# A change to a kernel

A Trainium2 kernel in raw Bass. Each change is traced through the code before it is run; then its result is given, and at the end why.

## The inputs

From the reference program:

~~~python
D_MODEL = 1024
BATCH = 1
SEQ = 256
DEPTH = 2
N_A_LAYERS = DEPTH // 2
N_B_LAYERS = DEPTH - N_A_LAYERS
HEAD_DIM = 64
RWKV_HEADS = D_MODEL // HEAD_DIM
DECAY_LORA = 64
AAA_LORA = 64
GATE_LORA = 160
ATTN_HEADS = D_MODEL // HEAD_DIM
KV_HEADS = 4
GROUP = ATTN_HEADS // KV_HEADS
WINDOW = 128
BLOCK = 128
D_FF = 2816
CONV_WIDTH = 3
RMS_EPS = 1e-6
GN_EPS = 64e-5
NEG_INF = -1e30
N_MIXERS = 2
CHUNK = 128
GMLP_WIDTH = 2 * D_MODEL
GMLP_GROUPS = 8
GMLP_GROUP_DIM = GMLP_WIDTH // GMLP_GROUPS
FOX_HEAD_DIM = 64
FOX_HEADS = D_MODEL // FOX_HEAD_DIM
FOX_WIDTH = FOX_HEADS * FOX_HEAD_DIM
Q_BLOCK = 128
D_FF_2 = 4 * D_MODEL
N_GMLP = (DEPTH + 1) // 2
N_FOX = DEPTH // 2
LN_EPS = 1e-5
_drawn_inputs = setup_inputs
def setup_inputs(seed=0):
    out = dict(first_inputs(seed))
    for name, value in second_inputs(seed + 1).items():
        if name != "x":
            out[name + "_2"] = value
    return out
def setup_inputs(seed=0):
    import zlib
    import numpy as np
    out = dict(_drawn_inputs(seed))
    spreads = {}
    factors = {'w_decay1': 8.0,
     'w_decay2': 8.0,
     'sinks': 5.565,
     'conv_b': 3.408,
     'gmlp_ln_g_2': 8.0,
     'gmlp_ln_b_2': 8.0,
     'fox_q_g_2': 30.947,
     'fox_k_g_2': 33.54,
     'mix_norm_g_2': 5.824,
     'mlp_norm_g_2': 3.805}
    for name, (base, spread) in spreads.items():
        noise = np.random.default_rng([zlib.crc32(name.encode()), seed]).standard_normal(out[name].shape)
        drawn = base * np.exp(spread * noise) if base else spread * noise
        out[name] = __import__('jax').numpy.asarray(drawn.astype(out[name].dtype))
    for name, factor in factors.items():
        out[name] = (out[name] * factor).astype(out[name].dtype)
    return out
~~~

## The kernel

This version passes the check below. Parts that the changes do not touch are left out, as marked.

~~~python
from contextlib import ExitStack
import concourse.bass as bass
from concourse import mybir
ACT = mybir.ActivationFunctionType
ALU = mybir.AluOpType
F32 = mybir.dt.float32
F32R = mybir.dt.float32r
AXX = mybir.AxisListType.X
P = 128
T = 256
NT = T // P
D = 1024
# ... lines 13 to 21 left out
RAW, RING = 6, 3
# ... lines 23 to 36 left out
def weight_stream(A):
    slots, at = [], {}
# ... lines 39 to 43 left out
        at[name] = len(slots)
# ... lines 45 to 61 left out
    phase("kept", [("KEPT",), ("KEPT",)])
# ... lines 63 to 98 left out
def build(nc, A, out):
    slots, at = weight_stream(A)
    special = [n for n, s in enumerate(slots) if s[0] in ("L1A", "L1G", "L2", "G2", "KEPT")]
    def unit0(n):
        return 2 * (n - sum(s < n for s in special))
# ... lines 104 to 106 left out
    with ExitStack() as ctx:
        def sb(name, shape, dt=F32):
            return ctx.enter_context(nc.sbuf_tensor(name, shape, dt))
        def sem(name):
            return ctx.enter_context(nc.semaphore(name))
        x_sb = sb("x_sb", [P, NT, D])
        xs = sb("xs", [P, NT, D])
        raw = sb("raw", [P, RAW, 2048])
        uhi = sb("uhi", [P, RING, 1024], F32R)
        ulo = sb("ulo", [P, RING, 1024], F32R)
# ... lines 117 to 166 left out
        gate_kept = raw[:, at["kept"] % RAW, :].rearrange("p (n c) -> p n c", c=D)
        bonus_kept = raw[:, (at["kept"] + 1) % RAW, :].rearrange("p (n c) -> p n c", c=D)
# ... lines 169 to 175 left out
        def core_at(g):
            return raw[:, :, :].rearrange("p r c -> p (r c)"), 2048 * ((at["v"] + 2 * g) % RAW)
# ... lines 178 to 188 left out
        def core_kept(n, g, name):
# ... lines 190 to 192 left out
            r = S(S_W + 512 * (g + 1), 512) if name == "TT" else                 raw[:, (at["v"] + 2 * g + 1) % RAW, 1536:2048]
            return r.rearrange("p (j u t) -> p j u t", u=2, t=HD)
        def core_u(n):
            return S(S_X + 1024 * n, 1024).rearrange("p (c j i) -> p c j i", c=2, i=HD)
        def core_tok(n, k):
            return S(S_X + 2048 + 2048 * n + 1024 * k, 1024)
        CORE_MM = {"a2": (("AdT", "Ad"),), "a4": (("A2T", "A2"), ("A2T", "Y0")), "a8": (("A4", "A4T"), ("A4T", "Y1")),
                   "x": (("A8T", "Y2"),), "l": (("AoT", "Xn"),), "lz": (("LT", "Z"),),
                   "lw": (("LT", "Z1"),), "z2": (("LT", "Z2"),)}
        TURNED = (0, 0, 4, 0, 4, 4, 0, 0)
        O_SPLITS = [("a2", 0, 1), ("a4", 0, 0), ("a8", 0, 0), ("a8", 0, 1)]
        CORE_NEED = {"a4": ["a2"], "a8": ["a4"], "x": ["a8"], "l": ["x", "sb"], "lz": ["l"], "lw": ["lz"], "z2": ["lw"],
                     "rv": ["sk"], "yk": ["sk"]}
        CORE_TI = {"a4": "a2", "a8": "a4", "lz": "x"}
        CORE_BANKS = {"rs": 1, "u": 1, "sv": 1, "bonus": 1, "kn": 1, "y": 0, "ys": 0, "yk": 0, "a2": 1, "x": 1, "l": 1, "lz": 1, "lw": 1, "z2": 1}
        ti_stages = [st for st in stages if st[0] in ("a2", "a4", "x")]
        ring_bank, ring_use, ring_total, held = {}, {}, [0] * 8, []
        ring_last = [-8, -7, -6, -5, -12, -11, -10, -9]
        for k, st in enumerate(stages):
            if st[0] == "st":
                n = stage_no[("sv", st[1], st[2])]
                ring_bank[k], ring_use[k] = ring_bank[n], ring_use[n]
                held.remove(ring_bank[k][0])
                continue
            free = range(8)
            if k < stage_no[("bonus", 0, 0)] or k > stage_no[("yk", 1, 0)]:
                free = range(4, 8)
            elif k > stage_no[("yk", 0, 0)]:
                free = range(2, 8)
            free = [b for b in free if b not in held and (b >= 4 or st[0] != "sv")]
            ring_bank[k] = sorted(free, key=lambda b: ring_last[b])[0:CORE_BANKS.get(st[0], 2)]
            if st[0] == "sv":
                held.append(ring_bank[k][0])
            ring_use[k] = []
            for b in ring_bank[k]:
                ring_last[b] = k
                ring_total[b] += 1
                ring_use[k].append(ring_total[b])
        head_cols = xs[:, 0, 0:T].rearrange("p (f c) -> p f c", c=32)
        head_rows = xs[:, 1, :].rearrange("p (f c) -> p f c", c=P)
        k_squares = gb[:, 0:2, :].rearrange("p g (f t) -> p (g f) t", t=T)
        def swa_kz(g, u):
            return S(W_KZ).rearrange("p (g u t) -> p g u t", u=2, t=T)[:, g, u, :]
        def fox_z(off):
            return S(off, 4096).rearrange("p (f u t) -> p f u t", u=2, t=T)
        def att_P(h):
            return S(AT_S + 384 * (h % 3), 384)
        def att_PT(h):
            return S(AT_PT + 384 * (h % 2), 384)
        def hid(buf, k):
            return buf[:, 2 * k:2 * k + 2, :]
        def ffn_buf(q):
            return 2 if q == NP1 - 1 else q % 2
# ... lines 246 to 251 stand in the diff
        consts_in = sem("consts_in")
        gb_in = [sem(f"gb_in{i}") for i in range(3)]
        built = sem("built")
        heads_built = sem("heads_built")
        pool_step = sem("pool_step")
        vec_ps = sem("vec_ps")
        vec_done = sem("vec_done")
        x_ready = sem("x_ready")
        x_tok = sem("x_tok")
        half_ps = sem("half_ps")
        x_part = sem("x_part")
        xsq_done = sem("xsq_done")
        xroot_done = sem("xroot_done")
        xscale_done = sem("xscale_done")
        spread_ps = sem("spread_ps")
        spread_done = sem("spread_done")
        scaled_done = sem("scaled_done")
        sq_done = sem("sq_done")
        rms_done = sem("rms_done")
        xs_done = sem("xs_done")
        tr_done = sem("tr_done")
        hT_done = sem("hT_done")
        xhi_done = sem("xhi_done")
        xlo_done = sem("xlo_done")
        hsq_done = sem("hsq_done")
        heps_done = sem("heps_done")
        hrms_done = sem("hrms_done")
        lora2_ps = sem("lora2_ps")
        lora2a_ps = sem("lora2a_ps")
        gpart_done = sem("gpart_done")
        proj_done = sem("proj_done")
        xx_done = sem("xx_done")
        lw_done = sem("lw_done")
        bon_done = sem("bon_done")
        mix_done = sem("mix_done")
        mixhi_done = sem("mixhi_done")
        mixlo_done = sem("mixlo_done")
        lora_ps = sem("lora_ps")
        lora_done = sem("lora_done")
        v_done = sem("v_done")
        rhi_done = sem("rhi_done")
        rlo_done = sem("rlo_done")
        rmix_done = sem("rmix_done")
        ksum_done = sem("ksum_done")
        knorm_done = sem("knorm_done")
        krecip_done = sem("krecip_done")
        omka_done = sem("omka_done")
        dd_done = sem("dd_done")
        ee_done = sem("ee_done")
        ops_done = sem("ops_done")
        core_ps = sem("core_ps")
        moved = [sem(f"moved{b}") for b in range(8)]
# ... lines 304 to 369 left out
        def slot_of(m):
            return unit_slot[m]
# ... lines 372 to 377 left out
        def landed_at(n):
            return 16 * sum(n_dmas(k) for k in range(n % RAW, n + 1, RAW))
        def kind(n):
            return "D" if slots[n][0] in ("D", "DK") else "U"
        def raw_unit(n, j):
            r = raw[:, n % RAW, :]
            if n in O_EARLY:
                r = S((S_X, S_MB)[O_EARLY.index(n)])
            if kind(n) == "D":
                return r[:, 1024 * j:1024 * j + 1024]
            return r.rearrange("p (k c) -> p k c", c=256)[:, :, 128 * j:128 * j + 128]
        O_AHEAD = [unit0(at["o"]) + RING, unit0(at["o"]) + RING + 1]
        EXTRA_FROM = {"ffn0": unit0(at["ffn0"]) + 1, "gd": unit0(at["gd"]) + 3, "fo": unit0(at["fo"]) + 5}
        EXTRA_TO = {"ffn0": unit0(at["gv"]) + 4, "gd": unit0(at["fk"]) + 4, "fo": len(unit_slot)}
        LAST_EXTRA = (unit0(at["ao"]), unit0(at["ffn1"]))
        GD_THIRD = unit0(at["gd"]) + 11
        def home(m):
            if m in O_AHEAD:
                return ("ahead", O_AHEAD.index(m))
            r = m % 6
            zone = [k for k in EXTRA_FROM if EXTRA_FROM[k] <= m < EXTRA_TO[k]]
            if r < 3 or not zone:
                return ("ring", m % RING)
            if r == 5 and (LAST_EXTRA[0] <= m < LAST_EXTRA[1] or zone[0] == "gd" and m < GD_THIRD):
                return ("ring", m % RING)
            return ("extra", r - 3)
        HOME = [home(m) for m in range(len(unit_slot))]
        BEFORE = [max([k for k in range(m) if HOME[k] == HOME[m]], default=None) for m in range(len(unit_slot))]
        def ring_of(m):
            kind_, e = HOME[m]
            if kind_ == "ring":
                return uhi[:, e, :], ulo[:, e, :]
            if kind_ == "extra":
                return more[:, e, 0, :], more[:, e, 1, :]
            return [b[:, 4 * e:4 * e + 4, :].rearrange("p f t -> p (f t)") for b in (xm_hi, xm_lo)]
        def extra_free(act, m):
            if m == EXTRA_FROM["ffn0"]:
                act.wait_ge(y_done, 4)
                act.wait_ge(lo_done, unit0(at["o"]) + 4)
            if m == LAST_EXTRA[1] + 1:
                act.wait_ge(att_on, 4)
            if m == EXTRA_FROM["gd"]:
                act.wait_ge(vln_done, 2)
            if m == GD_THIRD:
                act.wait_ge(prod_done, 2 * NP1 + 4)
            if m == EXTRA_FROM["fo"]:
                act.wait_ge(att_on, 8)
        def ring_unit(buf, m, n):
            r = ring_of(m)[0 if buf is uhi else 1]
            return r if kind(n) == "D" else r.rearrange("p (k c) -> p k c", c=128)
        def split_hi(act, m, i=None):
            if m >= len(unit_slot):
                return
            n, j = slot_of(m)
            k, u = (0, 0) if i is None else (16 * i, 12 * i)
            if n in O_EARLY:
                act.wait_ge(o_in[O_EARLY.index(n)], 16)
            else:
                act.wait_ge(landed[n % RAW], k + landed_at(n))
            if i is None:
                extra_free(act, m)
                if BEFORE[m] is not None:
                    act.wait_ge(unit_done, BEFORE[m] + 1)
# ... lines 441 to 448 stand in the diff
            dve.wait_ge(hi_done, u + m + 1)
            nc.vector.tensor_tensor(ring_unit(ulo, m, n), raw_unit(n, j),
                                    ring_unit(uhi, m, n).bitcast(F32), ALU.subtract).then_inc(lo_done, 1)
        FFN_TAIL = ((8, ((56, 57), (57, 58), (58, 60))), (9, ((60, 61), (61, 62), (62, 64))),
                    (10, ((64, 65), (65, 66), (66, 70))))
        MLP_TAIL = ((12, (54, 58)), (13, (58, 60)), (14, (60, 62)), (15, (62, 68)))
        def split_all(split, eng, m0, units):
            for k in range(*units):
                split(eng, m0 + k)
            return m0 + units[1]
        def mm(o, l, r, start, stop):
            return nc.tensor.matmul(o, l, r, start=start, stop=stop, skip_group_check=True)
# ... lines 461 to 466 stand in the diff
                mm(o, wh, mlo[:, k, :], False, False)
                last = mm(o, wl, mhi[:, k, :], False, k == NF - 1)
            return last.then_inc(unit_done, 1)
        def u_unit_wide(pe, m, o):
            pe.wait_ge(lo_done, m + 1)
            for k in range(NF):
                wh, wl = (b[:, 128 * k:128 * k + 128] for b in ring_of(m))
                mm(o, wh, xn[:, k, :, :].rearrange("p h t -> p (h t)"), k == 0, k == NF - 1)
                last = mm(o[:, 0:T], wl, xn_hi[:, k, :], False, k == NF - 1)
            return last.then_inc(unit_done, 1)
        def u_units_first(pe, m, outs, mhi, mlo, n0, hi_split, lo_split, halfway=None, low_outs=None):
            low_outs = low_outs or outs
            w = [[b.rearrange("p (k c) -> p k c", c=128) for b in ring_of(m + j)] for j in range(2)]
            for k in range(NF):
                if k == NF // 2 and halfway is not None:
                    halfway()
                pe.wait_ge(hi_split, n0 + k + 1)
                if k == 0:
                    pe.wait_ge(lo_done, m + 1)
                mm(outs[0], w[0][0][:, k, :], mhi[:, k, :], k == 0, False)
                mm(outs[0], w[0][1][:, k, :], mhi[:, k, :], False, False)
                if k == 0:
                    pe.wait_ge(hi_done, m + 2)
                mm(outs[1], w[1][0][:, k, :], mhi[:, k, :], low_outs is not outs and k == 0, False)
                if halfway is not None:
                    if k == 0:
                        pe.wait_ge(lo_done, m + 2)
                    mm(outs[1], w[1][1][:, k, :], mhi[:, k, :], False, False)
            if halfway is None:
                pe.wait_ge(lo_done, m + 2)
                for k in range(NF):
                    mm(outs[1], w[1][1][:, k, :], mhi[:, k, :], False, False)
            for j in range(2):
                for k in range(NF):
                    if j == 0:
                        pe.wait_ge(lo_split, n0 + k + 1)
                    last = mm(low_outs[j], w[j][0][:, k, :], mlo[:, k, :], False, k == NF - 1)
                last.then_inc(unit_done, 1)
# ... lines 505 to 510 stand in the diff
            for tok in range(NT):
                t = slice(P * tok, P * tok + P)
                for half in range(2):
                    c = slice(512 * half, 512 * half + 512)
                    if tok == 1 and half == 1 and n is not None:
                        pe.wait_ge(x_ready, n)
                    mm(acc(tok, half, base), lhi[:, t], wh[:, c], first, False)
                    mm(acc(tok, half, base), lhi[:, t], wl[:, c], False, False)
                if n0 is None:
                    for half in range(2):
                        c = slice(512 * half, 512 * half + 512)
                        last = mm(acc(tok, half, base), llo[:, t], wh[:, c], False, final)
            if n0 is not None:
                pe.wait_ge(xlo_done, n0)
                for tok in range(NT):
                    t = slice(P * tok, P * tok + P)
                    for half in range(2):
                        c = slice(512 * half, 512 * half + 512)
                        last = mm(acc(tok, half, base), llo[:, t], wh[:, c], False, final)
            return last.then_inc(unit_done, 1)
        XS_PIECES = [(0, 0), (0, 2), (1, 0), (1, 1), (1, 2)]
        def d_last_pair(pe, m, lhi, llo, base=0, beside=None):
            def products(tok, j, half, final):
                t, c = slice(P * tok, P * tok + P), slice(512 * half, 512 * half + 512)
                wh, wl = (b[:, c] for b in ring_of(m + j))
                mm(acc(tok, half, base), lhi[:, j, t], wh, False, False)
                mm(acc(tok, half, base), lhi[:, j, t], wl, False, False)
                return mm(acc(tok, half, base), llo[:, j, t], wh, False, final)
            for half in range(2):
                for j in range(2):
                    if half == 0:
                        pe.wait_ge(lo_done, m + j + 1)
                    last = products(0, j, half, j == 1)
                last.then_inc(half_ps, 1)
            for half in range(2):
                last = products(1, 0, half, False)
            last.then_inc(unit_done, 1)
            for half in range(2):
                if half and beside is not None:
                    beside()
                products(1, 1, half, True).then_inc((half_ps, unit_done)[half], 1)
        def d_gemm(pe, name, lhi, llo, nk=NF, base=0, before=None, by_token=False, n0=None, beside=None, n=None):
            m0 = unit0(at[name])
            for k in range(nk - 2 if by_token else nk):
                if before is not None:
                    before(k)
                d_unit(pe, m0 + k, lhi[:, k, :], llo[:, k, :], k == 0, k == nk - 1, base=base,
                       n0=None if n0 is None else n0 + k + 1, n=n if k == 0 else None)
            if by_token:
                if before is not None:
                    before(nk - 2)
                d_last_pair(pe, m0 + nk - 2, lhi[:, nk - 2:nk, :], llo[:, nk - 2:nk, :], base, beside)
        block = ctx.enter_context(nc.Block())
        @block.sync
        def _(sp):
            for n in range(NT):
                sp.dma_start(x_sb[:, n, :], A["x"][0][P * n:P * n + P, :]).then_inc(x_in[n], 16)
            def load(n, i=None):
                s = slots[n]
                if s[0] == "KEPT":
                    return
                if n >= RAW:
                    o = n - RAW
                    if o in special:
                        sp.wait_ge(*[(lora_ps, 2), (lora2_ps, 4), (lora_ps, 4), (gate_ps, 2), (y_done, 4),
                                      (y_done, 4)][special.index(o)])
                        if slots[o][0] == "L2":
# ... lines 578 to 583 stand in the diff
                        sp.dma_start(S((S_X, S_MB)[e]).rearrange("p (t c) -> p t c", c=1024),
                                     s[1][s[2]:s[2] + 256, s[3]:s[3] + 1024].rearrange("(t p) c -> p t c", p=P))\
                            .then_inc(o_in[e], 16)
                        return
                    if n in O_PIECES:
                        for g in range(2):
                            k = stage_no[("z2", 1, g)]
                            for b, use in zip(ring_bank[k], ring_use[k]):
                                sp.wait_ge(moved[b], use)
                        for q in range(4):
                            late = stage_no[("z2", 1, 1)] + 2 * (4 * O_PIECES.index(n) + q) + 2
                            sp.wait_ge(core_ps, min(late, len(stages)))
                            c = slice(256 * q, 256 * q + 256)
                            sp.dma_start(raw[:, n % RAW, :].rearrange("p (t c) -> p t c", c=1024)[:, :, c],
                                         s[1][s[2]:s[2] + 256, c].rearrange("(t p) c -> p t c", p=P))\
                                .then_inc(landed[n % RAW], 16)
                        return
                dst = raw[:, n % RAW, :]
                done = landed[n % RAW]
                step = 0
                if i is not None:
                    step = i * ((slots[n + RAW][2] - s[2]))
                if s[0] == "U":
                    sp.dma_start(dst.rearrange("p (k c) -> p k c", c=256),
                                 s[1].rearrange("(k p) c -> p k c", p=P)[:, :, bass.ds(s[2] + step, 256)])\
                        .then_inc(done, 16)
                elif s[0] == "D":
                    src = s[1][bass.ds(s[2] + step, 256), s[3]:s[3] + 1024]
                    sp.dma_start(dst.rearrange("p (t c) -> p t c", c=1024), src.rearrange("(t p) c -> p t c", p=P))\
                        .then_inc(done, 16)
                elif s[0] == "DK":
                    sp.dma_start(dst.rearrange("p (t c) -> p t c", c=512),
                                 s[1][s[2]:s[2] + 512, :].rearrange("(t p) c -> p t c", p=P)).then_inc(done, 16)
                elif s[0] == "L1A":
                    v = dst[:, 0:1024].rearrange("p (k c) -> p k c", c=128)
                    for j, w in enumerate((A["w_decay1"], A["a1"])):
                        sp.dma_start(v[:, :, 64 * j:64 * j + 64], w[0].rearrange("(k p) c -> p k c", p=P))\
                            .then_inc(done, 16)
                elif s[0] == "L1G":
                    sp.dma_start(dst[:, 0:1280].rearrange("p (k c) -> p k c", c=160),
                                 A["g1"][0].rearrange("(k p) c -> p k c", p=P)).then_inc(done, 16)
                elif s[0] == "L2":
                    sp.dma_start(dst[0:64, 0:1024], A["w_decay2"][0]).then_inc(done, 16)
                    sp.dma_start(dst[64:128, 0:1024], A["a2"][0]).then_inc(done, 16)
                elif s[0] == "G2":
                    sp.dma_start(dst[:, 0:1024], A["g2"][0][0:128, :]).then_inc(done, 16)
                    for i in range(4):
                        c = 512 * (i % 2)
                        sp.dma_start(dst[32 * i:32 * i + 32, 1024:1536], A["g2"][0][128:160, c:c + 512])\
                            .then_inc(done, 16)
            def ffn_stream(n0, head, body_slots, iters, total):
                for n in range(n0, n0 + head):
                    load(n)
                with sp.Fori(0, iters) as i:
# ... lines 638 to 643 left out
            ffn_stream(at["ffn0"], 2, RAW, 4, 3 * NP1)
            for n in range(at["kvd"], at["ffn1"]):
                load(n)
            ffn_stream(at["ffn1"], 2, RAW, 4, 3 * NP1)
            for n in range(at["gv"], at["mlp0"]):
                load(n)
            ffn_stream(at["mlp0"], 1, RAW, 4, 2 * NP2)
            for n in range(at["fk"], at["mlp1"]):
                load(n)
            ffn_stream(at["mlp1"], 1, RAW, 4, 2 * NP2)
            for n, s, v, c in ((0, x_tok, 8, slice(0, D)), (1, x_part, 16, slice(0, 512)), (1, x_ready, 8, slice(512, D))):
                sp.wait_ge(s, v)
                sp.dma_start(out[0][P * n:P * n + P, c], x_sb[:, n, c]).then_inc(out_done, 16)
            sp.wait_ge(out_done, 48)
# ... lines 658 to 660 left out
        def _(pool):
# ... lines 662 to 678 left out
                for i in range(4):
                    keep(head_rows[32 * i:32 * i + 32, 2 * i:2 * i + 2, :].rearrange("p e (u c) -> p e u c", c=HD),
                         [[-2, 2], [-1, 2], [0, HD]], 0, 1, ALU.is_equal)
            nc.gpsimd.memset(ident[:, :], 0.0)
            nc.gpsimd.memset(epsc[:, 0:1], RMS_EPS)
            nc.gpsimd.memset(epsc[:, 1:2], GN_EPS)
            nc.gpsimd.memset(epsc[:, 2:3], LN_EPS)
            nc.gpsimd.memset(epsc[:, 3:4], 0.0)
            step(nc.gpsimd.memset(hT[:, :, 0:1], 0.0))
            keep(ident[:, :], [[-1, P]], 0, 1, ALU.not_equal, 1.0)
            pool.sem_inc(built, 1)
            cw = A["conv_w"].rearrange("l j (f p) -> (l j f) p", p=P)
            rows = [(stg[0:8, 1, :], A["w_decay0"].rearrange("l (f p) -> (l f) p", p=P)),
                    (stg[8:16, 1, :], A["a0"].rearrange("l (f p) -> (l f) p", p=P)),
                    (stg[16:24, 1, :], A["k_k"].rearrange("l (f p) -> (l f) p", p=P)),
                    (stg[24:32, 1, :], A["k_a"].rearrange("l (f p) -> (l f) p", p=P)),
                    (stg[32:40, 1, :], A["r_k"].rearrange("l (f h) i -> (l f) (h i)", h=2)),
                    (stg[40:56, 1, :], A["mix_norm_g_2"].rearrange("l (f p) -> (l f) p", p=P)),
                    (stg[56:72, 1, :], A["mlp_norm_g_2"].rearrange("l (f p) -> (l f) p", p=P)),
                    (stg[72:80, 1, :], A["kv_g"].rearrange("(f p) -> f p", p=P)),
                    (stg[80:81, 1, 0:64], A["fox_q_g_2"]), (stg[80:81, 1, 64:128], A["fox_q_g_2"]),
                    (stg[81:82, 1, 0:64], A["fox_k_g_2"]), (stg[81:82, 1, 64:128], A["fox_k_g_2"]),
                    (stg[:, 2, :], cw[0:128, :]), (stg[:, 3, :], cw[128:256, :]), (stg[0:8, 4, :], cw[256:264, :]),
                    (stg[8:96, 4, :], A["conv_b"].rearrange("l (f p) -> (l f) p", p=P))]
            assert len(rows) == NCONST
            for d_, s_ in rows:
                pool.dma_start(d_, s_).then_inc(consts_in, 16)
            nc.gpsimd.memset(ones[:, :], 1.0)
            nc.gpsimd.memset(bones[:, :], 0.0)
            blocks = gb[:, 0, 0:512].rearrange("p (k t) -> p k t", t=P)
            nc.gpsimd.memset(blocks, 1.0)
            step(nc.gpsimd.memset(gb[:, 1, 0:T], 1.0))
            nc.gpsimd.memset(gb[:, 1, 0:T].rearrange("p (c t) -> p c t", t=HD)[:, :, 0:1], 0.0)
            step(nc.gpsimd.memset(causal[:, :], 1.0))
            nc.gpsimd.memset(bones[0:64, 0:64], 1.0)
            step(nc.gpsimd.memset(bones[64:128, 64:128], 1.0))
            keep(causal[:, :], [[1, P]], 0, -1)
            for k in (0, 1):
                keep(blocks[:, k, :], [[1, P]], -1, -1)
            keep(blocks[:, 1, :].rearrange("p (b r) -> p b r", r=16), [[-16, 8], [0, 16]], 0, 1)
            keep(blocks[:, 2, :].rearrange("p (b r) -> p b r", r=16), [[16, 8], [0, 16]], -1, -1)
            for h in range(2):
                r = slice(64 * h, 64 * h + 64)
                nc.gpsimd.tensor_copy(tm[r, 0, :], causal[r, r])
                nc.gpsimd.tensor_copy(tm[r, 1:4, :], blocks[r, 0:3, r])
                last = nc.gpsimd.tensor_copy(tm[r, 4, :], ident[r, r])
            step(last)
            pool.sem_inc(built, 1)
            pool.wait_ge(tr_done, 4)
            head_selectors()
            pool.sem_inc(heads_built, 1)
            def row(dst, src, s):
                n = src.shape[-1]
# ... lines 732 to 737 stand in the diff
            row(gb[:, 0, :], g[0, 1:2, :], gb_in[0])
            pool.wait_ge(x_ready, 1)
            row(gb[:, 1, :], g[0, 3:4, :], gb_in[1])
            row(gb[:, 0, :], g[1, 1:2, :], gb_in[0])
            row(gb[:, 2, :], g[1, 3:4, :], gb_in[2])
            pool.wait_ge(tr_done, 4 * 3)
            kz = S(W_KZ).rearrange("p (g u t) -> p g u t", u=2, t=T)
            step(nc.gpsimd.memset(kz[0:64, :, 1, :], 0.0))
            step(nc.gpsimd.memset(kz[64:128, :, 0, :], 0.0))
            pool.sem_inc(kz_built, 1)
            step(nc.gpsimd.memset(S(AT_MASK, 384), 0.0))
            for o in (0, 256):
                keep(S(AT_MASK + o, P), [[-1, P]], 0, 1, fill=-1e30)
            keep(S(AT_MASK + 128, P), [[1, P]], -1, -1, fill=-1e30)
            pool.dma_start(S(AT_SINK, H), A["sinks"][0:1, :].to_broadcast([P, H])).then_inc(aux_in, 16)
            pool.sem_inc(mask_done, 1)
            pool.wait_ge(x_ready, 3)
            pool.dma_start(S(G_W, 1024).rearrange("p (g s) -> p g s", s=P),
                           A["gmlp_w_s_2"][0].rearrange("g t s -> t g s")).then_inc(aux_in, 16)
            pool.dma_start(S(G_BS, 1024), A["gmlp_b_s_2"].rearrange("a g t -> a (g t)").to_broadcast([P, 1024]))\
                .then_inc(aux_in, 16)
            pool.wait_ge(unit_done, unit0(at["gv"]) + 1)
            pool.dma_start(S(G_LG, 2048), A["gmlp_ln_g_2"][0:1, :].to_broadcast([P, 2048])).then_inc(aux_in, 16)
            pool.dma_start(S(G_LB, 2048), A["gmlp_ln_b_2"][0:1, :].to_broadcast([P, 2048])).then_inc(aux_in, 16)
            pool.wait_ge(tr_done, 4 * 7)
            pool.dma_start(S(F_WF, 128).rearrange("p (k h) -> p k h", h=H),
                           A["fox_w_in_2"][0].rearrange("(k p) c -> p k c", p=P)[:, :, 4096:4112])\
                .then_inc(aux_in, 16)
            bf = A["fox_b_f_2"].rearrange("a (j u) -> u j a", u=2)
            for u in range(2):
                pool.dma_start(S(F_BF, 1)[8 * u:8 * u + 8, :], bf[u], allow_slow_non_contiguous=True)\
                    .then_inc(aux_in, 16)
            pool.wait_ge(aux_in, 16 * 8)
            nc.gpsimd.tensor_copy(S(F_WP, 128).rearrange("p (k u j) -> p k u j", u=2, j=8),
                                  S(F_WF, 128).rearrange("p (k j u) -> p k u j", u=2, j=8)).then_inc(wf_done, 1)
            pool.wait_ge(wf_done, 1)
            qz, kz = fox_z(F_QZ), fox_z(F_KZ)
            for z, fill in ((kz, 0.0), (qz, 1.0)):
                if fill:
                    pool.wait_ge(tr_done, 4 * 8)
                step(nc.gpsimd.memset(z[0:64, :, 1, :], fill))
                step(nc.gpsimd.memset(z[64:128, :, 0, :], fill))
            pool.sem_inc(kz_built, 1)
            step(nc.gpsimd.memset(S(AT_MASK, 384), 0.0))
            for o in (0, 256):
                keep(S(AT_MASK + o, P), [[-1, P]], 0, 1, fill=-3e38)
            pool.sem_inc(mask_done, 1)
            pool.wait_ge(cum_done, 1)
            for u in range(2):
                pool.dma_start(kz[64 * (1 - u):64 * (1 - u) + 1, :, u, :],
                               S(F_CUM, T)[8 * u:8 * u + 8, :]).then_inc(cum_in, 16)
        @block.tensor
        def _(pe):
# ... lines 791 to 860 left out
            l1a, l2, l1g = (raw[:, n % RAW, :] for n in special[0:3])
            pe.wait_ge(landed[special[0] % RAW], landed_at(special[0]))
# ... lines 863 to 879 left out
            pe.wait_ge(landed[special[1] % RAW], landed_at(special[1]))
# ... lines 881 to 891 left out
            pe.wait_ge(landed[special[2] % RAW], landed_at(special[2]))
# ... lines 893 to 903 left out
            pe.wait_ge(landed[special[3] % RAW], landed_at(special[3]))
            pe.wait_ge(lora_done, 3)
            pe.wait_ge(proj_done, 12)
            g2 = raw[:, special[3] % RAW, :]
# ... lines 908 to 1062 left out
            for tok in range(NT):
# ... lines 1064 to 1068 left out
                for j in range(5):
                    if j % 4 == 0:
                        pe.wait_ge(xlo_done, 4 * tok + (4 if j else 2))
                    if tok == 0:
                        pe.wait_ge(lo_done, m + j + 1)
# ... lines 1074 to 1131 left out
            for e in range(4):
                pe.wait_ge(lo_done, m + e + 1)
# ... lines 1134 to 1359 left out
        def _(act):
# ... lines 1361 to 1438 left out
                    if after is not None and q in after:
                        after[q]()
            proj_q = [0]
            def ends(name, nk=NF):
                upto(unit0(at[name]) + nk + (2 if name == "o" else 4))
            act.wait_ge(built, 1)
            warm(ACT.Sqrt)
            for tok in range(NT):
                act.wait_ge(x_in[tok], 16)
                rms(0, tok)
            act.wait_ge(vec_done, 1)
            for b in range(4):
                act.wait_ge(tr_done, b + 1)
                for f in range(2):
                    A_(hT[:, 2 * b + f, 1:T + 1], turned(0, 2 * b + f), ACT.Copy,
                       scale=col(V_NORM + 2 * b + f)).then_inc(hT_done, 1)
            for f in range(NF):
                if f % 4 == 0:
                    upto(f // 4 + 1)
                act.wait_ge(rmix_done, f + 1)
                A_(xn_hi[:, f, :], f3(S(S_W))[:, f, :], ACT.Copy).then_inc(rhi_done, 1)
            upto(3)
            act.wait_ge(lora_ps, 2)
            A_(lh[0:64, :], bank(7, T)[0:64, :], ACT.Tanh).then_inc(lora_done, 1)
            A_(lh[64:128, :], bank(7, T)[64:128, :], ACT.Copy).then_inc(lora_done, 1)
            def mixhi(k, src, dst):
                act.wait_ge(mix_done, k)
                A_(dst[:, :, :], f3(S(src)), ACT.Copy).then_inc(mixhi_done, 1)
            proj("r", f3(S(S_R)), after={1: lambda: mixhi(1, S_MA, xm_hi), 2: lambda: warm(ACT.Sigmoid)})
            act.wait_ge(vec_done, 2)
            for j, (dst, b0) in enumerate(((S_W, V_W0), (S_A, V_A0))):
                for q in range(4):
                    act.wait_ge((lora2_ps, lora2a_ps)[j], q + 1)
                    for t in range(2):
                        last = A_(f3(S(dst))[:, 2 * q + t, :], bank(4 * (1 - j) + q, T, T * t), ACT.Sigmoid,
                                  bias=col(b0 + 2 * q + t))
                    last.then_inc(proj_done, 1)
                    proj_q[0] += 1
            act.wait_ge(lora_ps, 3)
            A_(tg0, bank(4, T), ACT.Sigmoid).then_inc(lora_done, 1)
            act.wait_ge(lora_ps, 4)
            A_(lh[:, :], bank(5, T), ACT.Copy).then_inc(gpart_done, 1)
            mixhi(3, S_K, xn_hi)
            act.wait_ge(lora_ps, 5)
            A_(tg1, bank(6, T), ACT.Sigmoid).then_inc(lora_done, 1)
            def decays():
                act.wait_ge(dd_done, 1)
                A_(S(S_X), S(S_MA), ACT.Exp, scale=-KAPPA)
                A_(eS, eS, ACT.Exp, scale=-KAPPA)
                act.wait_ge(dd_done, 2)
                A_(S(S_MB), S(S_MB), ACT.Exp, scale=-KAPPA)
            def decays_back():
                step(A_(S(S_MA), S(S_MA), ACT.Exp, scale=KAPPA))
# ... lines 1492 to 1497 stand in the diff
            decays()
            decays_back()
            act.wait_ge(built, 2)
            act.wait_ge(mixlo_done, 2)
            proj("k", f3(S(S_K)), squares=k_squares, square_cols=V_KK, after={2: gates})
            warm(ACT.Sqrt)
            upto(19)
            act.wait_ge(ksum_done, 1)
            A_(k_norm, k_norm, ACT.Sqrt).then_inc(knorm_done, 1)
# ... lines 1507 to 1512 stand in the diff
                A_(S(S_MA, 1024), acc(n), ACT.Square).then_inc(ysq_done, 1)
            def gn_root(n):
                act.wait_ge(yvar_done, n + 1)
                A_(stat[:, 32:48], stat[:, 16:32], ACT.Sqrt, bias=epsc[:, 1:2], scale=1.0 / HD).then_inc(ystd_done, 1)
            def gated_hi(tok):
                for b in range(2):
                    act.wait_ge(tr_done, 4 + 2 * tok + b + 1)
                    A_(xn_hi[:, 4 * b:4 * b + 4, P * tok:P * tok + P],
                       bank(b).rearrange("p (f t) -> p f t", t=P), ACT.Copy).then_inc(xhi_done, 2)
            core_act = {"a2": ("A2",), "a4": ("A4",), "a8": ("A8T",), "l": ("LT",)}
            for k, (name, i, g) in enumerate(stages):
                if name not in (*core_act, "rv", "tok", "u", "bonus"):
                    continue
                if (name, i, g) == ("u", 2, 0):
                    gn_root(0)
                act.wait_ge(core_ps, k + 1)
                if name == "l":
                    act.wait_ge(ti_done, ti_stages.index(("x", i, g)) + 1)
                if name == "rv" and i == 0:
                    act.wait_ge(lo_done, unit0(at["o"]) + 2)
                if name == "tok" and i == 1:
                    act.wait_ge(lo_done, unit0(at["o"]) + 4)
                if name == "bonus":
                    A_(sm[:, 16:48], bank(ring_bank[k][0], 32), ACT.Copy).then_inc(bon_done, 1)
                    act.sem_inc(moved[ring_bank[k][0]], 1)
                    continue
                for q, b in enumerate(ring_bank[k]):
                    o = bank(b)
                    if name in core_act:
                        if q == len(core_act[name]):
                            break
                        ins = A_(core_buf(g, core_act[name][q]), by_head(o), ACT.Copy)
                    elif name == "rv":
                        ins = A_(core_u(i)[:, q, 4 * g:4 * g + 4, :], by_head(o[:, 0:256]), ACT.Copy)
                    elif name == "tok" and g == 0:
                        v, w = by_pair(core_tok(i, 0)[:, 512 * q:512 * q + 512]), by_pair(o)
                        A_(v[:, :, 0, :], w[:, :, 0, :], ACT.Copy)
                        A_(v[0:64, :, 1, :], w[64:128, :, 1, :], ACT.Copy)
                        ins = A_(v[64:128, :, 1, :], w[0:64, :, 1, :], ACT.Copy)
                    elif name == "tok":
                        ins = A_(core_tok(i, g)[:, 512 * q:512 * q + 512], o, ACT.Copy)
                    else:
                        ins = A_(core_u(i // 2)[:, i % 2, 4 * g:4 * g + 4, :], by_head(o[:, 0:256]), ACT.Copy)
                    ins.then_inc(moved[b], 1)
                if (name, i, g) == ("l", 1, 0):
                    gn_square(0)
                if (name, i, g) in O_SPLITS:
                    upto(unit0(at["o"]) + 1 + O_SPLITS.index((name, i, g)))
                if (name, i, g) == ("u", 3, 0):
                    gated_hi(0)
            upto(29)
            act.wait_ge(core_ps, len(stages))
# ... lines 1565 to 1640 left out
            for tok in range(NT):
# ... lines 1642 to 1645 left out
                act.sem_inc(proj_done, 1)
# ... lines 1647 to 1784 left out
            act.sem_inc(flog_ev, 1)
# ... lines 1786 to 1819 left out
        def _(dve):
# ... lines 1821 to 1855 left out
            def spread_out(k, n):
                dve.wait_ge(spread_ps, k)
                step(copy(tokscale[:, :], bank(3 + TURNED[n], T)))
                dve.sem_inc(spread_done, 1)
            def scaled(dst, src):
                return TT(f3(dst), f3(src), tokscale[:, :].unsqueeze(1).to_broadcast([P, 2, T]), ALU.mult)
            def split_x(s, g, hi=xn_hi, lo=xn_lo):
                for b in range(4):
                    dve.wait_ge(xhi_done, 8 * s + 2 * b + 2)
                    for f in range(2):
                        src, h, l = turned(s - (s > 2), 2 * b + f), hi[:, 2 * b + f, :].bitcast(F32), lo[:, 2 * b + f, :]
                        if g is None:
                            TT(l, src, h, ALU.subtract).then_inc(xlo_done, 1)
                        else:
                            STT(l, src, col(g + 2 * b + f), h, ALU.mult, ALU.subtract).then_inc(xlo_done, 1)
# ... lines 1871 to 1905 left out
            l1a = raw[:, special[0] % RAW, :].rearrange("p (s k c) -> p s k c", s=2, c=P)
            dve.wait_ge(landed[special[0] % RAW], landed_at(special[0]))
# ... lines 1908 to 1912 left out
            for b in range(4):
                dve.wait_ge(hT_done, 2 * b + 2)
                last = TT(f3(S(S_X))[:, 2 * b:2 * b + 2, :], hT[:, 2 * b:2 * b + 2, 0:T],
                          hT[:, 2 * b:2 * b + 2, 1:T + 1], ALU.subtract)
# ... lines 1917 to 1926 left out
            def mixlo(k, src, hi, lo):
                dve.wait_ge(mixhi_done, k)
                TT(lo[:, :, :], f3(S(src)), hi[:, :, :].bitcast(F32), ALU.subtract).then_inc(mixlo_done, 1)
            mix(0, S_W, rmix_done)
            for f in range(NF):
# ... lines 1932 to 1934 left out
                TT(xn_lo[:, f, :], f3(S(S_W))[:, f, :], xn_hi[:, f, :].bitcast(F32), ALU.subtract)\
# ... lines 1936 to 1970 left out
            step(TT(eS, gend[:, :, 0:3], gmid[:, :, 0:3], ALU.subtract))
            TT(eS, eS, gmid[:, :, 1:4], ALU.add)
            dve.wait_ge(mixlo_done, 1)
            TT(S(S_MA).rearrange("p (k t) -> p k t", t=HD), G4,
               sm[:, 48:80].unsqueeze(2).to_broadcast([P, 4 * NF, HD]), ALU.subtract).then_inc(dd_done, 1)
            dve.wait_ge(dd_done, 1)
            dve.wait_ge(lora_ps, 4)
            step(TT(S(S_MB), S(S_MA), S(S_W), ALU.subtract))
            dve.sem_inc(dd_done, 1)
# ... lines 1980 to 2016 left out
            dve.wait_ge(lo_done, 24)
# ... lines 2018 to 2021 left out
            def center(n):
# ... lines 2023 to 2028 left out
                TT(h16(xs[:, n, :]), h16(v), b16(mean), ALU.subtract).then_inc(vc_done, 1)
# ... lines 2030 to 2064 left out
            def gated_lo(tok, b):
                dve.wait_ge(xhi_done, 4 * tok + 2 * b + 2)
                c = slice(P * tok, P * tok + P)
                TT(xn_lo[:, 4 * b:4 * b + 4, c], bank(b).rearrange("p (f t) -> p f t", t=P),
                   xn_hi[:, 4 * b:4 * b + 4, c].bitcast(F32), ALU.subtract).then_inc(xlo_done, 2)
# ... lines 2070 to 2237 left out
            def hid_lo(HP, buf, k):
                dve.wait_ge(hhi_done, k + HP + 1)
                TT(hid(xm_lo, buf), S(C_H, 512).rearrange("p (f t) -> p f t", t=T), hid(xm_hi, buf).bitcast(F32),
                   ALU.subtract).then_inc(hlo_done, 1)
# ... lines 2242 to 2261 left out
            def attention(a, name, fox):
# ... lines 2263 to 2285 left out
                def half_lo(s):
                    for b in range(2):
                        dve.wait_ge(att_ohi, 4 * a + 2 * s + b + 1)
                        f = 4 * s + 2 * b
                        TT(xn_lo[:, f:f + 2, :], f3(bank(2 * s + b)), xn_hi[:, f:f + 2, :].bitcast(F32),
                           ALU.subtract).then_inc(att_olo, 1)
# ... lines 2292 to 2396 left out
            def mlp(l):
                m0, HP0 = unit0(at[f"mlp{l}"]), 2 * NP1 + NPG + l * NP2
                def square(q):
# ... lines 2400 to 2405 left out
                    dve.sem_inc(sum_done, 1)
# ... lines 2407 to 2508 left out
~~~

## The check

Each version is built for the chip and then run in the instruction-level simulator with its race detector on. The run must end, and the outputs must be finite and agree with the reference within bounds. A version can fail by a data race, a semaphore race, a deadlock, NaN or inf, wrong values, a read of memory that it has not written, or a refusal by the build. The simulator fills memory that was never written with NaN and refuses most reads of bytes that still belong to an earlier tile.

## Change 1, to the kernel above

~~~diff
--- before.py
+++ after.py
@@ -246,6 +246,7 @@
         landed = [sem(f"landed{i}") for i in range(RAW)]
         hi_done = sem("hi_done")
         lo_done = sem("lo_done")
+        pool_lo = sem("pool_lo")
         unit_done = sem("unit_done")
         x_in = [sem(f"x_in{n}") for n in range(NT)]
         gains_in = sem("gains_in")
@@ -441,8 +442,22 @@
             else:
                 act.wait_ge(unit_done, u + m - 5)
             nc.scalar.activation(ring_unit(uhi, m, n), raw_unit(n, j), ACT.Copy).then_inc(hi_done, 1)
+        POOL_UNITS = (9, 12, 15, 18, 21)
+        def wait_lo(eng, m):
+            n = sum(k <= m for k in POOL_UNITS)
+            if n and m < 24:
+                eng.wait_ge(pool_lo, n)
+        def pool_split(pool, m):
+            n, j = slot_of(m)
+            pool.wait_ge(hi_done, m + 1)
+            nc.gpsimd.tensor_tensor(ring_unit(ulo, m, n), raw_unit(n, j),
+                                    ring_unit(uhi, m, n).bitcast(F32), ALU.subtract).then_inc(pool_lo, 1)
         def split_lo(dve, m, i=None):
             if m >= len(unit_slot):
+                return
+            if m in POOL_UNITS:
+                dve.wait_ge(hi_done, m + 1)
+                dve.sem_inc(lo_done, 1)
                 return
             n, j = slot_of(m)
             u = 0 if i is None else 12 * i
@@ -461,6 +476,8 @@
         def u_unit(pe, m, o, mhi, mlo, i=None):
             u = 0 if i is None else 12 * i
             pe.wait_ge(lo_done, u + m + 1)
+            if i is None:
+                wait_lo(pe, m)
             for k in range(NF):
                 wh, wl = (b[:, 128 * k:128 * k + 128] for b in ring_of(m))
                 mm(o, wh, mhi[:, k, :], k == 0, False)
@@ -505,6 +522,8 @@
         def d_unit(pe, m, lhi, llo, first, final, i=None, base=0, n0=None, n=None):
             u = 0 if i is None else 12 * i
             pe.wait_ge(lo_done, u + m + 1)
+            if i is None:
+                wait_lo(pe, m)
             wh, wl = ring_of(m)
             if n0 is not None:
                 pe.wait_ge(xhi_done, n0)
@@ -578,6 +597,8 @@
                             sp.wait_ge(lora2a_ps, 4)
                     else:
                         sp.wait_ge(lo_done, (0 if i is None else 12 * i) + unit0(o) + 2)
+                        if i is None:
+                            wait_lo(sp, unit0(o) + 1)
                     if n in O_EARLY:
                         e = O_EARLY.index(n)
                         sp.wait_ge((ksum_done, ops_done)[e], 1)
@@ -732,6 +753,8 @@
                 pool.dma_start(dst, src.to_broadcast([P, n])).then_inc(s, 16)
             g = A["norm_g"]
             row(gb[:, 2, :], A["gn_b"][0:1, :], gb_in[2])
+            for m in POOL_UNITS:
+                pool_split(pool, m)
             pool.wait_ge(gnb_done, 2)
             row(gb[:, 2, :], A["gn_g"][0:1, :], gb_in[2])
             pool.wait_ge(tr_done, 4 * 2)
@@ -1492,6 +1515,7 @@
                 act.sem_inc(ee_done, 1)
             def gates():
                 act.wait_ge(lo_done, unit0(at["kept"] - RAW) + 2)
+                wait_lo(act, unit0(at["kept"] - RAW) + 1)
                 for tok in range(NT):
                     act.wait_ge(gate_ps, tok + 1)
                     A_(gate_kept[:, tok, :], acc(tok), ACT.Copy).then_inc(gate_done, 1)
@@ -1507,6 +1531,7 @@
             upto(24)
             act.wait_ge(unit_done, 24)
             act.wait_ge(lo_done, unit0(at["kept"] + 1 - RAW) + 2)
+            wait_lo(act, unit0(at["kept"] + 1 - RAW) + 1)
             for tok in range(NT):
                 A_(bonus_kept[:, tok, :], acc(tok), ACT.Copy).then_inc(v_done, 1)
             def gn_square(n):
~~~

### Trace

1. The hunks, in order.
 - A new semaphore `pool_lo`.
 - `POOL_UNITS = (9, 12, 15, 18, 21)`, `wait_lo` and `pool_split` are added. `split_lo` on the Vector queue no longer computes those units; it waits on `hi_done` and does `dve.sem_inc(lo_done, 1)`.
 - `u_unit` and `d_unit` add `wait_lo(pe, m)`.
 - `load` adds `wait_lo(sp, unit0(o) + 1)` before a raw slot is refilled.
 - The Pool queue runs the five splits between the `gn_b` row and `pool.wait_ge(gnb_done, 2)`.
 - `gates` and the `bonus_kept` copy add `wait_lo(act, ...)`.

2. Operand legality of `pool_split`. It reads `raw_unit` and `uhi` and writes `ulo`, all in SBUF, so the rule that GpSimd cannot touch PSUM is respected. The shapes and dtypes are those of the Vector form. `nc.gpsimd.tensor_tensor` takes the same arguments as the Vector call. No printed line speaks against it.

3. Which ring place do the Pool units take? `home(m)` gives `m % RING`, and 9, 12, 15, 18 and 21 all give place 0. For m = 9, `BEFORE[9]` is 6, so `split_hi` waits `unit_done` 7. Unit 6's reads of `ulo` place 0 are then over, `hi_done` reaches 10, and Pool writes. For m = 21 the wait is `unit_done` 19, so unit 18 is consumed. For m = 24 the activation waits `unit_done` 22, and unit 21's matmul had waited `pool_lo` 5. Reuse of the ring place is ordered by these chains.

4. Do the readers count `pool_lo` rightly? m = 8 gives n = 0, m = 9 gives 1, m = 11 gives 1, m = 12 gives 2, m = 21 to 23 give 5. Pool alone increments it, in order of m, so count n names the n-th split. The guard `m < 24` drops the wait only for later units, which `unit_done` carries. `d_last_pair` has no `wait_lo`, but if v is taken by token its pair is 22 and 23, and the earlier `d_unit` for 21 waited 5.

5. Raw refill: with o holding units 20 and 21, `wait_lo(sp, 21)` waits `pool_lo` 5; with 8 and 9 it waits 1. This covers Pool's read of `raw`. `gates` and `bonus_kept` likewise name the last unit of the slot that they overwrite.

6. Can Pool block? Its split of 21 needs `hi_done` 22, hence `unit_done` 19, hence `pool_lo` 4, which Pool has given. Work behind it (the `gn_g` row, later gains) belongs after `gnb_done` 2 or `tr_done` 8. No printed wait makes a unit up to 21 depend on that work, so no cycle is visible.

7. Now the meaning of `lo_done`. Before the change each increment was attached to a `tensor_tensor`: `.then_inc(lo_done, 1)`, fired at completion. For m = 9 the Vector queue now has:
 - unit 8: `nc.vector.tensor_tensor(ring_unit(ulo, 8, ...)...).then_inc(lo_done, 1)`;
 - unit 9: `dve.wait_ge(hi_done, 10)`, then `dve.sem_inc(lo_done, 1)`.
 Does the second increment wait for unit 8's write? No wait on `lo_done` 9 or on a step stands between them. The Trainium skill's PSUM page states that semaphore ops run on the sequencer, which waits only for prior engine instructions to be dispatched, not completed; an increment on such an instruction is not a completion signal.

8. Is there something in `hi_done` 10 that implies unit 8's low split is over? The activation for 9 needs `landed` and `unit_done` 7 only. It needs nothing from unit 8's low half. When Vector is behind, `hi_done` is already 10 or more as unit 8's subtraction is dispatched.

9. Run it: `lo_done` is 8 after unit 7. Unit 8's subtraction is in flight. The bare increment makes `lo_done` 9. `u_unit` for m = 8 has `pe.wait_ge(lo_done, 9)`, and `wait_lo` with m = 8 gives n = 0, so no second wait. By the printed lines TensorE may pass and read `ulo` place 2 while Vector is still writing it. By those lines the wait for 9 can be met by either of two increments. Nothing in the printed lines rules out the same shape at 11/12, 14/15, 17/18 and 20/21, where n counts only earlier Pool units. A load guarded by the count `unit0(o) + 2` has an odd last unit, such as 11, 17 or 23. As far as the printed lines show, for 11 and 17 the early increment of 12 or 18 could stand in for the unfinished split in the same way.

10. Could the bare increment be harmless in this kernel's habit? Most printed uses put a `step(...)` first: `step(copy(tokscale[:, :], ...))` then `dve.sem_inc(spread_done, 1)`, `step(last)` then `pool.sem_inc(built, 1)`, `step(TT(S(S_MB), ...))` then `dve.sem_inc(dd_done, 1)`. An exception is the `"bonus"` stage, where `act.sem_inc(moved[...], 1)` follows an activation directly; that activation also feeds `bon_done`, and lines left out may order the bank through it. So the exception does not prove completion order. The body of `step` is left out.

11. Another place: `dve.wait_ge(lo_done, 24)` near line 2017 has no `pool_lo` beside it. `lo_done` 24 needs `hi_done` 24, whose activation needed `unit_done` 21, so units up to 20 are consumed, but Pool's read of unit 21's raw half could still be running. The next four lines, which may write the v slots of `raw`, are left out, so this stays open and the verdict does not rest on it.

12. Weighing. The `pool_lo` side is carefully covered; the fault is on `lo_done`, whose increments now come from both engine completion and the sequencer with no order between the neighbours at 8/9. It is met first at unit 8/9, ahead of the possible raw conflict at 21. The forecast is a semaphore race on `lo_done`, with the data race on `ulo` as its consequence. The remaining doubt is whether the simulator holds the bare increment behind the preceding Vector instruction.

Verdict before the run: it fails with a semaphore race (chance of passing: 29 in 100).

### Result

The version failed with a semaphore race.

~~~text
SemaphoreRace: DVE (I-12036) increments semaphore 107:lo_done from 9 to 10 and is not ordered after SP (I-76)'s wait for it >= 8, which can be met by DVE (I-12019) (incremented it to 8) and also by this update: on hardware the wait may pass after either.
~~~

## Trying a fix

Step 7 found it: unit 9's bare `dve.sem_inc(lo_done, 1)` is the 9 to 10 update, ordered after neither SP's wait for 8 nor unit 7's increment to 8. It needs a wait for count `m`. Step 11's wait and `u_unit_wide` also lack `pool_lo`.

~~~diff
--- before.py
+++ after.py
@@ -458,4 +458,5 @@
             if m in POOL_UNITS:
                 dve.wait_ge(hi_done, m + 1)
+                dve.wait_ge(lo_done, m)
                 dve.sem_inc(lo_done, 1)
                 return
@@ -487,4 +488,5 @@
         def u_unit_wide(pe, m, o):
             pe.wait_ge(lo_done, m + 1)
+            wait_lo(pe, m)
             for k in range(NF):
                 wh, wl = (b[:, 128 * k:128 * k + 128] for b in ring_of(m))
@@ -2041,4 +2043,5 @@
             dve.wait_ge(ops_done, 1)
             dve.wait_ge(lo_done, 24)
+            wait_lo(dve, 23)
             def h16(ap):
                 return ap.rearrange("p (h i) -> p h i", i=HD)
~~~

Before unit m's bare increment, exactly m increments exist, so the new wait orders it after all of them and cannot block on later work. `wait_lo(dve, 23)` asks for `pool_lo` 5, which needs only `hi_done` 22. The wide form waits only below unit 24. The remaining risk is a left-out reader of a Pool unit, or a left-out Pool dependency that closes a cycle. Chance of passing: 77 in 100.

The patched version passed the check.

The run confirms that the waits together satisfy the check, though not on a chip. `dve.wait_ge(lo_done, m)` cures the fault; Vector gives up raising the count beside its unfinished subtraction. The two `wait_lo` lines guess at left-out code and were not tested alone. "`pool_lo` 5, which needs only `hi_done` 22" is false: Pool must also pass `pool.wait_ge(tr_done, 4)`. `u_units_first` lacks `wait_lo` too, which matters only if left-out callers give it a Pool unit.

## Why change 1 failed

An increment that a `>=` wait did not count is safe when ordered after that wait or after the increments it counted. The Trainium skill's PSUM page gives the reason the bare one is not: dispatch is not completion. Before the change, every printed `lo_done` increment sat on a Vector instruction of one FIFO queue. A chip could be harmed too (not run): SP may refill `raw` before a subtraction ends.

The trace in hindsight. The forecast was right, by the real cause. Step 7 decided it, and step 8 rightly found that `hi_done` 10 supplies no order behind Vector's subtraction.

Step 12's "It is met first at unit 8/9" has the right increment, unit 9's, but not the reported wait, which is SP's for 8 and should mean that unit 7 is done. Its "carefully covered" says too much: step 11's wait, `u_unit_wide` and `u_units_first` had no `pool_lo` wait beside them. Step 9 followed TensorE's wait for 9 there and SP's loads ending at units 11 and 17, but not the slot that ends at unit 7.

The result settles step 12's doubt: the checker does not treat the bare increment as ordered behind earlier Vector work. Step 11's doubt about `raw` stays open: the first run stopped at another race, and the patched version has a wait at that place, so neither run shows whether it was needed. Step 4's by-token case was a supposition.

To carry over. When work moves to another engine but its old queue still raises the shared counter with a bare `sem_inc`, test every waiter for a smaller count: the bare increment is safe beside that wait if it is ordered after the wait or after the increments that the wait counted. A wait on all earlier completion increments, placed before the bare one, is enough for every such waiter.
